# A change to a kernel

A Trainium2 kernel in raw Bass. Each change is traced through the code before it is run; then its result is given, and at the end why.

## The inputs

From the reference program:

~~~python
D_MODEL = 2048
BATCH = 1
SEQ = 1024
DEPTH = 1
DEC_BATCH = 8
DEC_SEQ = 1
PAST_LEN = 1024
PAGE_SIZE = 128
N_META = 16
POOL_WINDOWS = (2, 4, 8, 16)
N_POOL_GROUPS = len(POOL_WINDOWS)
POOL_W = D_MODEL // 2
POOL_GROUP = POOL_W // N_POOL_GROUPS
POOL_PAD = max(POOL_WINDOWS) - 1
ATTN_W = D_MODEL // 2
HEAD_DIM = 128
N_HEADS = ATTN_W // HEAD_DIM
N_KV_HEADS = 2
GQA_GROUP = N_HEADS // N_KV_HEADS
N_IDX_HEADS = 16
IDX_DIM = 64
TOPK_MAX = 256
Q_BLOCK = 128
D_MIX = POOL_W + ATTN_W
SPLIT_WIDTHS = (POOL_W, POOL_W, N_HEADS * HEAD_DIM, N_KV_HEADS * HEAD_DIM, N_KV_HEADS * HEAD_DIM,
                ATTN_W, N_IDX_HEADS * IDX_DIM, IDX_DIM, N_IDX_HEADS)
D_IN_PROJ = sum(SPLIT_WIDTHS)
RMS_EPS = 1e-6
kernel_name = 'hymba_pool_dsa_alibi_step'
_drawn_inputs = setup_inputs
def setup_inputs(seed: int = 0) -> dict:
    key = jax.random.key(seed)
    ks = jax.random.split(key, 14)
    n_pages = PAST_LEN // PAGE_SIZE
    n_used = DEC_BATCH * n_pages
    n_phys = n_used + max(1, n_used // 4)
    nrm = jax.random.normal
    page_table = jax.random.permutation(ks[0], n_phys)[:n_used].reshape(DEC_BATCH, n_pages).astype(jnp.int32)
    return {
        'x_prompt': nrm(ks[1], (BATCH, SEQ, D_MODEL), jnp.float32),
        'x_sample': nrm(ks[2], (DEC_BATCH, DEC_SEQ, D_MODEL), jnp.float32),
        'cache_k': nrm(ks[3], (DEPTH, n_phys, PAGE_SIZE, N_KV_HEADS, HEAD_DIM), jnp.float32),
        'cache_v': nrm(ks[4], (DEPTH, n_phys, PAGE_SIZE, N_KV_HEADS, HEAD_DIM), jnp.float32),
        'cache_idx_k': nrm(ks[5], (DEPTH, n_phys, PAGE_SIZE, IDX_DIM), jnp.float32),
        'state_pool': nrm(ks[6], (DEPTH, DEC_BATCH, POOL_PAD, POOL_W), jnp.float32),
        'page_table': page_table,
        'meta_tokens': nrm(ks[7], (N_META, D_MODEL), jnp.float32),
        'norm_g': 1.0 + 0.1 * nrm(ks[8], (DEPTH, D_MODEL), jnp.float32),
        'w_in': nrm(ks[9], (DEPTH, D_MODEL, D_IN_PROJ), jnp.float32) * D_MODEL ** -0.5,
        'w_pool': nrm(ks[10], (DEPTH, N_POOL_GROUPS, POOL_GROUP, POOL_GROUP), jnp.float32) * POOL_GROUP ** -0.5,
        'pool_scale': 1.0 + 0.1 * nrm(ks[11], (DEPTH, POOL_W), jnp.float32),
        'w_out': nrm(ks[12], (DEPTH, D_MIX, D_MODEL), jnp.float32) * D_MIX ** -0.5,
        'final_norm_g': 1.0 + 0.1 * nrm(ks[13], (D_MODEL,), jnp.float32),
    }
def setup_inputs(seed=0):
    import zlib
    import numpy as np
    out = dict(_drawn_inputs(seed))
    spreads = {}
    factors = {}
    for name, (base, spread) in spreads.items():
        noise = np.random.default_rng([zlib.crc32(name.encode()), seed]).standard_normal(out[name].shape)
        drawn = base * np.exp(spread * noise) if base else spread * noise
        out[name] = jnp.asarray(drawn.astype(out[name].dtype))
    for name, factor in factors.items():
        out[name] = (out[name] * factor).astype(out[name].dtype)
    return out
~~~

## The kernel

This version passes the check below. Parts that the changes do not touch are left out, as marked.

~~~python
from contextlib import ExitStack
import concourse.bass as bass
import numpy as np
from concourse import mybir
F32 = mybir.dt.float32
F32R = mybir.dt.float32r
I32 = mybir.dt.int32
ALU = mybir.AluOpType
ACT = mybir.ActivationFunctionType
AX = mybir.AxisListType
D = 2048
META, SEQ, NSAMP = 16, 1024, 8
L = META + SEQ
T = L + NSAMP
NTILE = -(-T // 128)
TAIL = L - 128 * (NTILE - 1)
POOLW, GROUP, PAD = 1024, 256, 15
HEADS, KVH, HD = 8, 2, 128
IH, ID = 16, 64
PAST, PAGE, NPAGES = 1024, 128, 8
# ... lines 21 to 23 left out
C_U, C_ZP, C_Q, C_K, C_V, C_ZA, C_QI, C_KI, C_WI = np.cumsum(
    [0, POOLW, POOLW, HEADS * HD, KVH * HD, KVH * HD, HEADS * HD, IH * ID, ID]).tolist()
DIN = C_WI + IH
KT = D // 128
HALF = KT // 2
NMAIN = C_QI // 128
NQI = IH * ID // 128
# ... lines 31 to 36 left out
BANK = 512
# ... lines 38 to 48 left out
def cols_of(i):
    return 128 if i < NTILE - 1 else T - 128 * i
# ... lines 51 to 56 left out
K_ID, K_TQ, K_ESEL, K_ONEB, K_SLOPE, K_TOKEN, K_CINV, K_STATE, K_S = np.cumsum(
    [0, 128, NTILE, 128, 8, 1, TAIL, 4 * 16, 4 * 8]).tolist()
K_ALL = K_S + L
# ... lines 60 to 78 left out
def build(nc, io):
# ... lines 80 to 82 left out
    w_out, fin_g, consts = io["w_out"], io["final_norm_g"], io["consts"]
    proj = nc.dram_tensor("proj_scratch", (DIN, T), F32, kind="Internal").ap()
# ... lines 85 to 93 left out
    with ExitStack() as top:
        def sem(name):
            return top.enter_context(nc.semaphore(name))
        def sb(name, shape, dt=F32, ctx=top):
            return ctx.enter_context(nc.sbuf_tensor(name, shape, dt))
        ps = top.enter_context(nc.psum_tensor("ps", [128, 8, BANK], F32))
        psf = ps[:, :, :].rearrange("p b c -> p (b c)")
        cst = sb("cst", [128, K_S])
        ident = cst[:, K_ID:K_ID + 128]
        pages = sb("pages", [1, NSAMP * NPAGES], I32)
        with ExitStack() as c1:
            wslot = sb("wslot", [128, 4, NPAGES, KVH * HD], F32, c1)
# ... lines 106 to 108 left out
        with ExitStack() as c1:
            with ExitStack() as c2:
                skt1 = sb("skt1", [128, 4, PAST], F32, c2)
            akh = sb("akh", [128, KVH, L], F32R, c1)
            akl = sb("akl", [128, KVH, L], F32R, c1)
            kvtok = sb("kvtok", [128, NTILE, 2 * KVH * HD], F32, c1)
# ... lines 115 to 121 stand in the diff
            vnew0 = sb("vnew0", [1, NSAMP // 2 * KVH * HD], F32, c1)
            with ExitStack() as c2:
                prob = sb("prob", [128, NPROB, 4, L], F32, c2)
            with ExitStack() as c2:
                head0 = sb("head0", [128, 4 * L - NPAGES * KVH * HD], F32, c2)
                vslot3 = sb("vslot3", [128, NPAGES, KVH * HD], F32, c2)
                head1 = sb("head1", [128, 4 * L - NPAGES * KVH * HD], F32, c2)
                vslot6 = sb("vslot6", [128, NPAGES, KVH * HD], F32, c2)
                head2 = sb("head2", [128, 4 * L - NPAGES * KVH * HD], F32, c2)
                vslot7 = sb("vslot7", [128, NPAGES, KVH * HD], F32, c2)
        with ExitStack() as c1:
            oparts = sb("oparts", [128, KT, 2, T], F32R, c1)
            ohi, olo = oparts[:, :, 0, :], oparts[:, :, 1, :]
        with ExitStack() as c1:
            late = sb("late", [128, 2 * KT, T], F32, c1)
        ahi = sb("ahi", [128, KT, T], F32R)
        alo = sb("alo", [128, KT, T], F32R)
# ... lines 139 to 176 left out
        with ExitStack() as c1:
# ... lines 178 to 181 left out
            pu = sb("pu", [128, 2, T], F32, c1)
            pt = sb("pt", [128, 2, T], F32, c1)
            with ExitStack() as c2:
                pz = sb("pz", [128, 2, T], F32, c2)
            ulast = sb("ulast", [128, POOLW // 128, PAD + NSAMP], F32, c1)
            ulrow = sb("ulrow", [PAD + NSAMP, POOLW], F32, c1)
            strow = sb("strow", [NSAMP * PAD, POOLW], F32, c1)
        with ExitStack() as c1:
            with ExitStack() as c2:
# ... lines 191 to 197 stand in the diff
            zsamp = sb("zsamp", [128, HEADS, NSAMP], F32, c1)
            ast = sb("ast", [128, 3, NPROB, 4], F32, c1)
            sfold = sb("sfold", [128, 3], F32, c1)
            osamp = sb("osamp", [128, HEADS, NSAMP], F32, c1)
            vtail = sb("vtail", [128, KVH, T - 128 * (NTILE - 1)], F32, c1)
            kin = sb("kin", [128, KVH, T], F32, c1)
# ... lines 204 to 208 left out
        vin = wraw[:, 0:2, :, :].rearrange("p g k n -> p g (k n)")
# ... lines 210 to 212 left out
        S = {}
# ... lines 214 to 233 left out
        B_MAIN = 1 + NQI
        B_OUT = B_MAIN + NMAIN
# ... lines 236 to 249 left out
        def load_half(q, n, s, src, width=128, add1=0, guard=True):
            p = pair(n)
            if guard:
                q.wait_ge(S["w_lo"], 2 * before(n) + s + 1 + 4 * add1)
# ... lines 254 to 256 left out
        def load_block(q, n, src, width=128, i=None, guard=True):
            for s in range(2):
                load_half(q, n, s, src, width, 0 if i is None else i, guard)
        def split_hi(act, n, s, width=128, i=None, first=False):
            p = pair(n)
            add1, add4 = (0, 0) if i is None else (i, 4 * i)
            act.wait_ge(S[f"w_in{2 * p + s}"], 16 * loads(n) + 16 * add1)
            if not first:
                act.wait_ge(S["w_used"], 2 * n + s - 1 + add4)
            hi = whi if n else khi0
            nc.scalar.activation(hi[:, s, :, 0:width], wraw[:, 2 * p + s, :, 0:width],
                                 ACT.Copy).then_inc(S["w_hi"], 1)
        def split_lo(dve, n, s, width=128, i=None):
# ... lines 270 to 273 left out
            nc.vector.tensor_tensor(lo[:, s, :, 0:width], wraw[:, 2 * p + s, :, 0:width],
                                    hi[:, s, :, 0:width].bitcast(F32), ALU.subtract).then_inc(S["w_lo"], 1)
        def project(pe, n, width=128, i=None, first=False):
            add2, add4 = (0, 0) if i is None else (2 * i, 4 * i)
            if not first:
                pe.wait_ge(S["evac"], before(n) + 1 + add2)
            for s in range(2):
                pe.wait_ge(S["w_lo"], 2 * n + s + 1 + add4)
                for a in range(s * HALF, s * HALF + HALF):
                    last = step(n, a, width)
                last.then_inc(S["w_used"], 1)
# ... lines 285 to 344 left out
        def step_among(pe, n, a):
            if a == 0:
                pe.wait_ge(S["evac"], before(n) + 1)
            if a % HALF == 0:
                pe.wait_ge(S["w_lo"], 2 * n + a // HALF + 1)
            last = step(n, a)
            if a % HALF == HALF - 1:
                last.then_inc(S["w_used"], 1)
# ... lines 353 to 409 left out
        def load_pages(q, src, dst, b, half, arrived):
            first = half * NPAGES // 2
            for k, page in enumerate(page_ids(q, b, first, NPAGES // 2)):
                q.dma_start(dst[:, first + k, :], src[0, bass.ds(page, 1), :, :, :].rearrange("o s d e -> (o s) (d e)")
                            ).then_inc(S[arrived], 16)
        def load_keys(q, b, half):
            if b == 6:
# ... lines 417 to 424 stand in the diff
                q.wait_ge(S["sk_turned"], 4 * 3 + b - 4 + 1)
            load_pages(q, cv, value_slot(b), b, half, f"cv_in{half}" if b < 4 else f"cv{half}_in{b}")
        def slope(h):
            return 2.0 ** -(h + 1)
        def quarter(i, r):
            nb = i + 1
            return range(r * nb // 4, (r + 1) * nb // 4)
        def evacuate(act, n, width=128, i=None, func=None, first=False, stored=True, scale=1.0):
            p = parity(n)
            add1, add4 = (0, 0) if i is None else (i, 4 * i)
            act.wait_ge(S["w_used"], 2 * n + 2 + add4)
            if not first and stored:
                act.wait_ge(S[f"stored{p}"], 16 * (uses(n) - 1) + 16 * add1)
            f = func or ACT.Copy
            b = 3 * pair(n)
            if 1 <= n <= NQI:
                nc.scalar.activation(stage[:, p, RANKED:T].rearrange("p (c t) -> p c t", c=2),
                                     ps[:, b:b + 2, 0:RANKED_CHUNKS[0][1]], f, scale=scale).then_inc(S["evac"], 1)
                return
            if chunks_of(n) is SPOKEN_CHUNKS:
                nc.scalar.activation(stage[:, p, META:T].rearrange("p (c t) -> p c t", c=3),
                                     ps[:, b:b + 3, 0:THIRD], f, scale=scale).then_inc(S["evac"], 1)
                return
            nc.scalar.activation(stage[0:width, p, 0:700].rearrange("p (c t) -> p c t", c=2),
                                 ps[0:width, b:b + 2, 0:350], f, scale=scale)
            nc.scalar.activation(stage[0:width, p, 700:T], ps[0:width, b + 2, 0:T - 700],
                                 f, scale=scale).then_inc(S["evac"], 1)
        def store_block(act, n, dst, width=128, i=None):
            p = parity(n)
            add2 = 0 if i is None else 2 * i
            act.wait_ge(S["evac"], n + 1 + add2)
            t0 = RANKED if 1 <= n <= NQI else 0
            act.dma_start(dst[:, t0:T], stage[0:width, p, t0:T]).then_inc(S[f"stored{p}"], 16)
        ATILES = [8, 7, 6, 5, 4, 3, 2, 1, 0]
        AUNITS = [(i, g) for i in ATILES for g in range(KVH)]
        NHEAD = 4 * len(AUNITS)
        LAG = 7
        def back_blocks(k):
# ... lines 463 to 465 left out
            return [(v, j) for j in quarter(AUNITS[v][0], r)]
# ... lines 467 to 470 left out
        sout = head0[:, 0:2 * PAST].rearrange("p (a c) -> p a c", a=2)[:, :, 0:KVH * HD]
# ... lines 472 to 476 left out
        OPERAND_ORDER = [2, 3, 0, 1] + list(range(4, KT))
        def sample_out(b):
            at = 32 * (b % 4)
# ... lines 480 to 485 stand in the diff
            if i in SOFF:
                return score_of(i)
            return dist01[:, 128 * (i * (i + 1) // 2):128 * (i * (i + 1) // 2) + keys_of(i)]
        def page_ids(q, b, first=0, count=NPAGES):
            at = b * NPAGES + first
            _, ids = nc.values_load_multi_w_load_instructions(
                pages[0:1, at:at + count], engines=[q.engine], min_val=0, max_val=NPHYS - 1)
            return ids
        @block.sync
        def _(sp):
            sp.dma_start(cst[:, :], consts[:, 0:K_S]).then_inc(S["cst_in"], 16)
            sp.dma_start(pages[:, :], ptab.rearrange("(o b) k -> o (b k)", o=1)).then_inc(S["pages_in"], 16)
            for i in range(NTILE):
                if i >= 3:
                    sp.wait_ge(S["x_turned"], 4 * (i - 2))
                for r0, n, src in x_parts(i):
                    sp.dma_start(xt[r0:r0 + n, i % 3, :], src).then_inc(S[f"x_in{i % 3}"], 16)
# ... lines 503 to 508 left out
            sp.wait_ge(S["w_lo"], 1)
# ... lines 510 to 523 left out
            for r in range(2):
                sp.dma_start(relub[64 * r:64 * r + 64, :], proj[C_KI:C_WI, 0:L]).then_inc(S["kiraw_in"], 16)
# ... lines 526 to 540 left out
            with nc.allow_non_contiguous_dma(reason="128 single weights"):
                for h in range(2):
                    for m in range(IH // 2):
                        w = C_WI + IH // 2 * h + m
                        sp.dma_start(wlast[TAIL * m:TAIL * m + TAIL, h:h + 1],
                                     proj[w:w + 1, L - TAIL:L].rearrange("o t -> t o")).then_inc(S["wlast_in"], 16)
# ... lines 547 to 551 left out
            with nc.allow_non_contiguous_dma(reason="128 single weights"):
                for b in range(NSAMP):
                    sp.dma_start(wcol[16 * b:16 * b + 16, :], proj[C_WI:DIN, L + b:L + b + 1]).then_inc(S["wcol_in"], 16)
            def load_new_keys(j):
                if j:
                    sp.wait_ge(S["slogits"], j)
                with nc.allow_non_contiguous_dma(reason="one new key"):
                    for b in range(2):
                        sp.dma_start(ikt[64 * b:64 * b + 64, PAST:PAST + 1],
                                     proj[C_KI:C_WI, L + 2 * j + b:L + 2 * j + b + 1]).then_inc(S["ikn_in"], 16)
# ... lines 562 to 573 left out
            for s in range(2):
                load_main_half(B_MAIN + NX + 1, s)
# ... lines 576 to 581 left out
                sp.dma_start(io["new_pool_sample"][0, b, 0:PAD - 1, :], state[0, b, 1:PAD, :]).then_inc(S["outs"], 16)
            for s in range(2):
                load_main_half(B_MAIN + NX + 2, s)
            first = B_MAIN + NX + 3
# ... lines 586 to 600 stand in the diff
                if s >= 2:
# ... lines 602 to 607 stand in the diff
                sp.dma_start(zin[:, s % 2, :, 0:c], proj[C_ZA:C_QI, 128 * i:128 * i + c].rearrange("(h p) t -> p h t", p=128)
                             ).then_inc(S[f"az_in{s % 2}"], 16)
# ... lines 610 to 623 stand in the diff
                             kvtok[:, 0:NTILE - 1, cols]).then_inc(S["kv_out"], 16)
                sp.dma_start(io[f"new_{name}_prompt"][0, 0, full:L].rearrange("t g d -> t (g d)"),
                             kvtok[0:TAIL, NTILE - 1, cols]).then_inc(S["kv_out"], 16)
                sp.dma_start(io[f"new_{name}_sample"][0, :, 0].rearrange("b g d -> b (g d)"),
                             kvtok[TAIL:TAIL + NSAMP, NTILE - 1, cols]).then_inc(S["kv_out"], 16)
            sp.wait_ge(S["ak_lo"], 1)
            sp.wait_ge(S["knew_kept"], 1)
            for half, new in enumerate((vnew0, vnew1)):
                r = TAIL + NSAMP // 2 * half
                sp.dma_start(new[0:1, :].rearrange("o (b c) -> o b c", b=NSAMP // 2),
                             kvtok[r:r + NSAMP // 2, NTILE - 1, KVH * HD:2 * KVH * HD]).then_inc(S["vnew_in"], 16)
            load_q(2)
            for u, (i, g) in enumerate(AUNITS):
                sp.wait_ge(S["gated"], u + 1)
# ... lines 638 to 654 left out
                if u == len(AUNITS) - 2:
                    sp.wait_ge(S["p_turned"], blocks_to(len(AUNITS)))
# ... lines 657 to 666 left out
            def load_early_x(t):
                for r0, n, src in x_parts(t):
                    sp.dma_start(fh6[r0:r0 + n, t, :], src).then_inc(S["fx_in"], 16)
            for k in range(6, KT):
                if k == POOLW // 128:
# ... lines 672 to 676 left out
                    for p in range(2):
                        sp.wait_ge(S[f"o_stored{p}"], 16 * len(AUNITS[p::2]))
# ... lines 679 to 694 left out
            for u in range(2, UNITS):
                c = 128 * (u % NOUT)
                load_block(sp, B_OUT + u, w_out[0, :, c:c + 128])
                if u == NOUT + 2:
                    sp.wait_ge(S["w_used"], 2 * (B_OUT + NOUT))
# ... lines 700 to 706 left out
            for at, t in enumerate(LATE_TILES):
                sp.wait_ge(S["f_done"], 6 + at + 1)
# ... lines 709 to 716 left out
        def _(act):
            def turned_hi(i):
                for q in range(4):
                    act.wait_ge(S["x_turned"], 4 * i + q + 1)
                    c = cols_of(i)
                    nc.scalar.activation(ahi[:, 4 * q:4 * q + 4, 128 * i:128 * i + c],
                                         ps[:, TBANKS[q], :].rearrange("p (k t) -> p k t", k=4)[:, :, 0:c],
                                         ACT.Copy).then_inc(S["a_hi"], 1)
# ... lines 725 to 754 left out
            nc.scalar.activation(khi[:, :], relub[:, :], ACT.Copy).then_inc(S["ki_hi"], 1)
            def query_hi(n):
# ... lines 757 to 761 left out
                nc.scalar.activation(index_queries(n, 0, 128), qraw[:, :, 0:c], ACT.Copy).then_inc(S["q_hi"], 1)
# ... lines 763 to 779 left out
            for what, *x in samples_order():
                if what == "step":
                    step_act(act, *x)
                if what == "turn":
# ... lines 784 to 787 left out
                    nc.scalar.activation(ikt[:, 0:PAST], psf[:, 3072:3072 + PAST], ACT.Copy).then_inc(S["ik_copied"], 1)
            B_GRP = B_MAIN + 2 * (POOLW // 128)
# ... lines 790 to 802 left out
            nc.scalar.activation(ulrow[:, :], psf[0:PAD + NSAMP, 3072:4096], ACT.Copy).then_inc(S["ul_kept"], 1)
            act.wait_ge(S["st_summed"], 1)
            nc.scalar.activation(sst[:, :, :], psf[:, 3072:3072 + 64].rearrange("p (c b) -> p c b", b=NSAMP),
                                 ACT.Copy).then_inc(S["st_kept"], 1)
# ... lines 807 to 809 left out
            def pool_group(g, i2, func, first=False, heads=None):
                for q in range(4):
# ... lines 812 to 817 left out
                    if q == 0:
                        if not first:
                            act.wait_ge(S["p_gated"], g)
                            act.wait_ge(S["p_stored"], g * 16)
                        act.wait_ge(S["ul_out"], 32)
                        nc.scalar.activation(psg[:, :], psc[:, bass.ds(g * 2, 2)], ACT.Copy).then_inc(S["psg_kept"], 1)
# ... lines 824 to 830 left out
                for x in range(6):
# ... lines 832 to 834 left out
                    nc.scalar.activation(pt[:, m, t0:t0 + tn], ps[:, 6 + x % 2, 0:tn], ACT.Identity,
                                         scale=psg[:, m:m + 1]).then_inc(S["p_scaled"], 1)
            groups = POOLW // GROUP
# ... lines 838 to 842 left out
            for q in range(4):
# ... lines 844 to 846 left out
                r0 = (n - B_MAIN) * 128
                store_block(act, n, proj[r0:r0 + 128, :])
                split_hi(act, n + 1, 1)
                if q == 0:
                    g = groups - 1
                    act.wait_ge(S["p_gated"], g)
                    act.wait_ge(S["p_stored"], g * 16)
                    act.dma_start(pu[:, :, :], proj[g * GROUP:(g + 1) * GROUP, :].rearrange("(c p) t -> p c t", p=128)
                                  ).then_inc(S["p_in"], 16)
                    act.dma_start(pz[:, :, :], proj[C_ZP + g * GROUP:C_ZP + (g + 1) * GROUP, :]
# ... lines 857 to 859 left out
            for x in range(6):
                m, c = divmod(x, 3)
                t0, tn = CHUNKS[c]
# ... lines 863 to 891 stand in the diff
                    i = AUNITS[v][0]
                    act.wait_ge(S["p_turned"], t + 1)
                    if t >= 2:
                        act.wait_ge(S["pv_mm"], t - 1)
                    kn = min(128, L - 128 * j)
                    w = 4 * rows_of(i)
                    nc.scalar.activation(pts[0:kn, t % 2, 0:w], ps[0:kn, 5 + t % 2, 0:w], ACT.Copy
                                         ).then_inc(S["pt_copied"], 1)
# ... lines 900 to 905 stand in the diff
                    act.wait_ge(S["amax"], k)
                    x = prob_of(u)[0:n, r, 0:w]
                    h = 4 * AUNITS[u][1] + r
                    nc.scalar.activation(x, x, ACT.Exp, bias=ast[0:n, 0, u % NPROB, r:r + 1], scale=slope(h),
                                         accum_out=ast[0:n, 1, u % NPROB, r:r + 1]).then_inc(S["aexp"], 1)
                if k % 2 and 3 <= k < NHEAD + 2:
                    u, r = divmod(k - 2, 4)
                    n, w = rows_of(AUNITS[u][0]), keys_of(AUNITS[u][0])
# ... lines 914 to 919 stand in the diff
            for m in range(0, NSAMP * KVH, 2):
                act.wait_ge(S["sk_turned"], m + 1)
                if m >= 8:
                    act.wait_ge(S["sqk"], m // 4 - 1)
                nc.scalar.activation(turned_keys(m), psf[:, 0:PAST], ACT.Copy).then_inc(S["sk_copied0"], 1)
# ... lines 925 to 929 left out
            for s in range(2):
                split_hi(act, B_OUT, s)
# ... lines 932 to 940 left out
            act.wait_ge(S["o_stored0"], 16 * len(AUNITS[0::2]))
            nc.scalar.activation(sptnew, ps[0:1, 2, 0:128], ACT.Copy).then_inc(S["spt_copied0"], 1)
# ... lines 943 to 953 left out
            def out_evacuate(u):
                n = B_OUT + u
                p, b = parity(n), 3 * pair(n)
                act.wait_ge(S["w_used"], 2 * n + 2)
# ... lines 958 to 961 left out
                nc.scalar.activation(to, banks_, ACT.Copy).then_inc(S["evac"], 1)
# ... lines 963 to 1010 left out
            nc.scalar.activation(x, x, ACT.Copy, scale=fst[:, 9, t:t + 1]).then_inc(S["f_act"], 1)
# ... lines 1012 to 1015 left out
        def _(dve):
# ... lines 1017 to 1022 left out
            def turned_lo(i):
                for q in range(4):
# ... lines 1025 to 1027 left out
                    nc.vector.tensor_tensor(alo[:, 4 * q:4 * q + 4, out],
                                            ps[:, TBANKS[q], :].rearrange("p (k t) -> p k t", k=4)[:, :, 0:c],
                                            ahi[:, 4 * q:4 * q + 4, out].bitcast(F32),
                                            ALU.subtract).then_inc(S["a_lo"], 1)
# ... lines 1032 to 1069 left out
            nc.vector.tensor_tensor(klo[:, :], relub[:, :], khi[:, :].bitcast(F32),
                                    ALU.subtract).then_inc(S["ki_lo"], 1)
            def query_lo(n):
# ... lines 1073 to 1078 left out
                nc.vector.tensor_tensor(low, qraw[64:128, :, 0:c], low.bitcast(F32), ALU.subtract).then_inc(S["q_lo"], 1)
# ... lines 1080 to 1161 left out
            blocks = B_OUT - first
# ... lines 1163 to 1169 left out
            dve.wait_ge(S["spos_in"], 16)
            for t in TOPK_TILES:
                n = 128 if t < NTILE - 1 else 40
                x = score_of(t)[0:n, :]
                chain(nc.vector.tensor_scalar(x, x, (NEG_TAKEN + NEG_MASK) / 2, NEG_BIAS, ALU.is_gt, ALU.mult))
                chain(nc.vector.scalar_tensor_tensor(out=x, in0=x, scalar=cst[0:n, K_TQ + t:K_TQ + t + 1],
                                                     in1=spos[0:n, 0:keys_of(t)], op0=ALU.add, op1=ALU.add))
# ... lines 1177 to 1185 stand in the diff
                nc.vector.tensor_tensor(ql[:, s % 2, :, 0:c], qin[:, s % 2, :, 0:c],
                                        qh[:, s % 2, :, 0:c].bitcast(F32), ALU.subtract).then_inc(S["aq_lo"], 1)
# ... lines 1188 to 1197 stand in the diff
                n, w = rows_of(i), keys_of(i)
                dve.wait_ge(S["aexp"], 4 * u + r + 1)
                inverse = nc.vector.reciprocal(ast[0:n, 2, u % NPROB, r:r + 1], ast[0:n, 1, u % NPROB, r:r + 1])
# ... lines 1201 to 1206 left out
            def gate(u):
                i, g = AUNITS[u]
# ... lines 1209 to 1216 left out
                nc.vector.tensor_tensor(osb[:, u % 2, :, 0:n],
                                        ps[:, out_bank(u), 0:4 * n].rearrange("p (h t) -> p h t", h=4),
                                        zin[:, qbuf(u), 4 * g:4 * g + 4, 0:n], ALU.mult).then_inc(S["gated"], 1)
            for k in range(NHEAD):
                u, r = divmod(k, 4)
                i, g = AUNITS[u]
# ... lines 1223 to 1229 left out
                nc.vector.tensor_tensor_reduce(x, dist_of(i)[0:n, :], psf[0:n, o:o + w], 1.0, NEG_TAKEN, ALU.add,
                                               ALU.max, peak).then_inc(S["abias"], 1)
                dve.wait_ge(S["abias"], k + 1)
# ... lines 1233 to 1238 stand in the diff
                    gate(u - 3)
                if k == 32:
                    chain(nc.vector.memset(qz[:, :, :], 0.0))
                    for m in range(NSAMP * KVH):
                        b, kv = sample_turn(m)
                        at = 8 * (b // 4) + 4 * kv
                        x = nc.vector.tensor_copy(qz[:, m, at:at + 4], qsamp[:, 4 * kv:4 * kv + 4, b])
                    x.then_inc(S["qz_made"], 1)
            normalize(len(AUNITS) - 1, 2)
            normalize(len(AUNITS) - 1, 3)
            gate(len(AUNITS) - 3)
            gate(len(AUNITS) - 2)
            gate(len(AUNITS) - 1)
            def operand_lo(n):
                k = OPERAND_ORDER[n]
                dve.wait_ge(S["o_hi"], n + 1)
                nc.vector.tensor_tensor(olo[:, k, :], orow[:, 3 - n % 4, :], ohi[:, k, :].bitcast(F32),
                                        ALU.subtract).then_inc(S["o_lo"], 1)
# ... lines 1257 to 1279 left out
            for half in range(2):
                for g in range(KVH):
                    heads, mates = slice(4 * g, 4 * g + 4), slice(4 * half, 4 * half + 4)
                    at = 128 * (KVH * half + g)
# ... lines 1284 to 1292 left out
            def add_residual(u):
# ... lines 1294 to 1303 left out
                a, at = n // 4, slice(128 * (n % 4), 128 * (n % 4) + 128)
# ... lines 1305 to 1363 left out
        def _(pe):
            pe.wait_ge(S["cst_in"], 16)
            for i in range(NTILE):
# ... lines 1367 to 1378 left out
                if i == 3:
                    pe.wait_ge(S["w_lo"], 2)
                if i in (5, 6):
                    pe.wait_ge(S["w_lo"], i - 2)
# ... lines 1383 to 1393 left out
            for n in (0, 1):
                for a in range(KT):
                    last = step(n, a, WIDTH0 if n == 0 else 128, chunks=[2 - n])
                    if a % HALF == HALF - 1:
                        last.then_inc(S["w_used"], 1)
            pe.wait_ge(S["evac"], 1)
            for i in range(NTILE):
                n = cols_of(i)
                at = 3072 + 80 * i if i < 6 else 3584 + 80 * (i - 6)
# ... lines 1403 to 1409 left out
            for what, *x in indexer_order():
# ... lines 1411 to 1419 left out
                if u == 0:
                    pe.wait_ge(S["evac"], B_MAIN)
# ... lines 1422 to 1425 left out
                if o % BANK:
                    whole, rest = [(w % BANK + BANK * b, BANK) for b in range(w // BANK)], [(0, w % BANK)]
                else:
                    whole = [x for x in banks(w) if x[0] < 2 * BANK]
                    rest = [x for x in banks(w) if x[0] >= 2 * BANK]
# ... lines 1431 to 1496 left out
            B_GRP = B_MAIN + 2 * (POOLW // 128)
            def pool_group(g, first, i2):
# ... lines 1499 to 1502 left out
                for x in range(6):
# ... lines 1504 to 1507 left out
                    else:
                        pe.wait_ge(S["p_scaled"], g * 6 + x - 1)
                    for k in range(2):
                        last = nc.tensor.matmul(ps[:, 6 + x % 2, 0:tn], pw[:, k, 128 * m:128 * m + 128],
                                                pu[:, k, t0:t0 + tn], start=k == 0, stop=k == 1)
                    last.then_inc(S["p_mm"], 1)
            with pe.Fori(0, 2) as g:
                pool_group(g, B_GRP, g * 2)
            for g in range(2, POOLW // GROUP):
                pool_group(g, B_GRP + 4 * g, None)
            with pe.Fori(0, (B_OUT - B_GRP - 16) // 2) as i:
                project(pe, B_GRP + 16, i=i)
# ... lines 1520 to 1548 stand in the diff
                pieces = banks(w) if o % BANK == 0 else [(BANK * b + w % BANK, BANK) for b in range(w // BANK)]
                rest = [x for x in pieces if x[1] < BANK] if w > 2 * BANK else []
                if o % BANK:
                    rest = [(0, w % BANK)]
                for part in ([x for x in pieces if x not in rest], rest):
# ... lines 1554 to 1559 stand in the diff
                last.then_inc(S["aqk"], 1)
            def weighted(t, v, j):
                i, g = AUNITS[v]
                n = rows_of(i)
                kn = min(128, L - 128 * j)
                pe.wait_ge(S["pt_copied"], t + 1)
                if j == 0 and v > 1:
                    pe.wait_ge(S["gated"], v - 1)
                if j == 0 and v == 1:
                    pe.wait_ge(S["abias"], 4 * KVH)
                nc.tensor.matmul(ps[:, out_bank(v), 0:4 * n], kvtok[0:kn, j, 256 + 128 * g:256 + 128 * g + 128],
                                 pts[0:kn, t % 2, 0:4 * n], start=j == 0, stop=j == i).then_inc(S["pv_mm"], 1)
            def turn_block(t, v, j):
                i, g = AUNITS[v]
                n = rows_of(i)
                kn = min(128, L - 128 * j)
                if j == 0:
                    pe.wait_ge(S["normed0"], 2 * v + 2)
                    pe.wait_ge(S["normed1"], 2 * v + 2)
                if t >= 2:
                    pe.wait_ge(S["pt_copied"], t - 1)
                for h in range(4):
                    last = nc.tensor.transpose(ps[0:kn, 5 + t % 2, n * h:n * h + n],
                                               prob_of(v)[0:n, h, 128 * j:128 * j + kn], ident[0:n, 0:n])
                last.then_inc(S["p_turned"], 1)
            t, waiting = 0, None
            for k in range(NHEAD + LAG):
                blocks = [(t + m, v, j) for m, (v, j) in enumerate(back_blocks(k))]
                t += len(blocks)
                for block in blocks[0:1]:
# ... lines 1590 to 1595 stand in the diff
                    turn_block(*block)
                    weighted(*blocks[m])
                waiting = blocks[-1] if blocks else None
            if waiting:
# ... lines 1600 to 1624 left out
            pe.wait_ge(S["pt_copied"], blocks_to(len(AUNITS)))
            pe.wait_ge(S["gated"], len(AUNITS) - 1)
# ... lines 1627 to 1651 left out
            pe.wait_ge(S["evac"], before(B_OUT) + 1)
            pe.wait_ge(S["w_lo"], 2 * B_OUT + 1)
# ... lines 1654 to 1658 left out
            pe.wait_ge(S["gated"], len(AUNITS))
            nc.tensor.transpose(ps[0:1, 2, 0:128], sprob[:, PAST:PAST + 1], ident).then_inc(S["sp_turned"], 1)
# ... lines 1661 to 1664 left out
            for half in range(2):
                for part in range(2):
                    if half == 0:
                        pe.wait_ge(S[f"cv_in{part}"], 16 * 4 * NPAGES // 2)
                        continue
                    for b in range(4, NSAMP):
                        pe.wait_ge(S[f"cv{part}_in{b}"], 16 * NPAGES // 2)
# ... lines 1672 to 1681 left out
            for half in range(2):
                for g in range(KVH):
                    at = 128 * (KVH * half + g)
                    last = nc.tensor.transpose(ps[:, 7, at:at + 128], sout[:, half, 128 * g:128 * g + 128], ident)
            last.then_inc(S["so_turned"], 1)
            def turn_h(u):
                n = B_OUT + u
                pe.wait_ge(S["evac"], n + 1)
# ... lines 1690 to 1700 left out
            for u in range(UNITS):
                n = B_OUT + u
                pe.wait_ge(S["evac"], before(n) + 1)
                for s in range(2):
                    pe.wait_ge(S["w_lo"], 2 * n + s + 1)
# ... lines 1706 to 1709 left out
                    last.then_inc(S["w_used"], 1)
            turn_h(UNITS - 1)
        @block.gpsimd
        def _(pool):
# ... lines 1714 to 1750 left out
            for g in range(POOLW // GROUP):
# ... lines 1752 to 1754 left out
                for c in range(2):
                    u = pu[:, c, :]
                    a, b = pt[:, 0, :], pt[:, 1, :]
                    src, dst, step = u, a, 1
                    while step < w:
                        nc.gpsimd.tensor_copy(dst[:, 0:step], src[:, 0:step])
                        chain(nc.gpsimd.tensor_tensor(dst[:, step:L], src[:, step:L], src[:, 0:L - step], ALU.add))
                        src, dst, step = dst, (b if dst is a else a), 2 * step
                    nc.gpsimd.tensor_tensor(src[:, 0:16], src[:, 0:16], cst[:, K_CINV + 16 * g:K_CINV + 16 * g + 16], ALU.mult)
                    nc.gpsimd.tensor_scalar(src[:, 16:L], src[:, 16:L], 1.0 / w, None, ALU.mult)
                    chain(nc.gpsimd.tensor_tensor(dst[:, 0:NSAMP], sst[:, 2 * g + c, :], u[:, L:T], ALU.add))
                    chain(nc.gpsimd.tensor_scalar(dst[:, 0:NSAMP], dst[:, 0:NSAMP], 1.0 / w, None, ALU.mult))
                    nc.gpsimd.tensor_tensor(u[:, 0:L], src[:, 0:L], u[:, 0:L], ALU.subtract)
                    chain(nc.gpsimd.tensor_tensor(u[:, L:T], dst[:, 0:NSAMP], u[:, L:T], ALU.subtract))
                nc.gpsimd.engine_nop().then_inc(S["p_mixed"], 1)
                pool.wait_ge(S["p_scaled"], 6 * (g + 1))
                nc.gpsimd.tensor_tensor(pz[:, :, :], pz[:, :, :], pt[:, :, :], ALU.mult).then_inc(S["p_gated"], 1)
                pool.wait_ge(S["p_gated"], g + 1)
                pool.dma_start(mixt[GROUP * g:GROUP * (g + 1), :].rearrange("(c p) t -> p c t", p=128), pz[:, :, :]
                               ).then_inc(S["p_stored"], 16)
            for t in range(FIRST_TOPK):
                pool.wait_ge(S["dist_made"], FIRST_TOPK)
# ... lines 1777 to 1783 stand in the diff
            pool.wait_ge(S["p_turned"], blocks_to(len(AUNITS)))
            for b in (0, 1, 2, 3, 6, 7, 4, 5):
                load_values(pool, b, 1)
            pool.wait_ge(S["fg_in"], 16)
            for q in range(3):
                pool.wait_ge(S["squared"], 24 + 3 * (q + 1))
                for t in LATE_TILES:
                    n = cols_of(t)
# ... lines 1792 to 1795 left out
_OUTS = [("y_prompt", (1, SEQ, D)), ("y_sample", (NSAMP, 1, D)),
         ("new_k_prompt", (1, 1, L, KVH, HD)), ("new_v_prompt", (1, 1, L, KVH, HD)),
# ... lines 1798 to 1800 left out
def kernel(**inputs):
# ... lines 1802 to 1806 left out
    io = {n: nc.dram_tensor(n, a.shape, mybir.dt.from_np(a.dtype), kind="ExternalInput").ap()
          for n, a in arrays.items()}
    for n, shape in _OUTS:
        io[n] = nc.dram_tensor(n, shape, F32, kind="ExternalOutput").ap()
    build(nc, io)
    r = _run(nc, [arrays], core_ids=[0])
    return tuple(r.results[0][n] for n, _ in _OUTS)
~~~

## The check

Each version is built for the chip and then run in the instruction-level simulator with its race detector on. The run must end, and the outputs must be finite and agree with the reference within bounds. A version can fail by a data race, a semaphore race, a deadlock, NaN or inf, wrong values, a read of memory that it has not written, or a refusal by the build. The simulator fills memory that was never written with NaN and refuses most reads of bytes that still belong to an earlier tile.

## Change 1, to the kernel above

~~~diff
--- before.py
+++ after.py
@@ -115,7 +115,7 @@
             pts = sb("pts", [128, 2, BANK], F32, c1)
             with ExitStack() as c2:
                 vslot = sb("vslot", [128, 3, NPAGES, KVH * HD], F32, c2)
-            qin = sb("qin", [128, 2, HEADS, 128], F32, c1)
+            zin = sb("zin", [128, 2, HEADS, 128], F32, c1)
             qh = sb("qh", [128, 2, HEADS, 128], F32R, c1)
             ql = sb("ql", [128, 2, HEADS, 128], F32R, c1)
             slot = sb("slot", [128, 2, NPAGES, KVH * HD], F32, c1)
@@ -191,7 +191,7 @@
                 vnew1 = sb("vnew1", [1, NSAMP // 2 * KVH * HD], F32, c2)
             spos = sb("spos", [128, L], F32, c1)
             dist01 = sb("dist01", [128, 3 * 128], F32, c1)
-            zin = sb("zin", [128, 2, HEADS, 128], F32, c1)
+            qin = sb("qin", [128, 2, HEADS, 128], F32, c1)
             osb = sb("osb", [128, 2, 4, 128], F32, c1)
             knew = sb("knew", [128, KVH, NSAMP], F32, c1)
             qsamp = sb("qsamp", [128, HEADS, NSAMP], F32, c1)
@@ -417,8 +417,9 @@
                 for n in (B_OUT - 2, B_OUT - 1):
                     q.wait_ge(S[f"stored{parity(n)}"], 16 * uses(n))
             if b == 7:
-                q.wait_ge(S["ak_lo"], 1)
+                q.wait_ge(S["ak_lo"], KVH)
                 q.wait_ge(S["knew_kept"], 1)
+                q.wait_ge(S["kv_turned"], len(TURNS))
             load_pages(q, ck, key_slot(b), b, half, f"ck_in{half}")
         def load_values(q, b, half):
             if b in (4, 5):
@@ -480,6 +481,22 @@
             return ps[at:at + 32, 5 + b // 4, 0:KVH * HD]
         def out_bank(u):
             return 7 if u % 2 == 0 else 2
+        TURNS = [(kv, i) for kv in (1, 0) for i in range(0, NTILE, 2)]
+        DVE_TURNS = (4, 6, 8)
+        ACT_TURNS = tuple(x for x in range(len(TURNS)) if x not in DVE_TURNS)
+        def turn_bank(x):
+            return (6, 7, 5)[x % 3]
+        def turn_kept(eng, x):
+            if x in DVE_TURNS:
+                eng.wait_ge(S["kvtok_kept1"], DVE_TURNS.index(x) + 1)
+            else:
+                eng.wait_ge(S["kvtok_kept0"], ACT_TURNS.index(x) + 1)
+        def turned_rows(x):
+            kv, i = TURNS[x]
+            c = slice(kv * KVH * HD, (kv + 1) * KVH * HD)
+            if i == NTILE - 1:
+                return kvtok[0:cols_of(i), i, c], ps[0:cols_of(i), turn_bank(x), 0:KVH * HD]
+            return kvtok[:, i:i + 2, c], ps[:, turn_bank(x), :].rearrange("p (i c) -> p i c", i=2)
         def blocks_to(u):
             return sum(i + 1 for i, _ in AUNITS[:u])
         def dist_of(i):
@@ -586,15 +603,6 @@
             with sp.Fori(0, (B_OUT - first) // 2) as i:
                 for n in (first, first + 1):
                     load_block(sp, n, w_in[0, :, bass.ds(i * 256 + 128 * (n - B_MAIN), 128)], i=i)
-            sp.wait_ge(S["p_stored"], 16 * 4)
-            sp.dma_start(spos[:, :], consts[:, K_S:K_ALL]).then_inc(S["spos_in"], 16)
-            sp.dma_start(kin[:, :, :], proj[C_K:C_V, :].rearrange("(b p) t -> p b t", p=128)).then_inc(S["kin_in"], 16)
-            sp.wait_ge(S["w_lo"], 2 * (B_OUT - 1))
-            last = 128 * (NTILE - 1)
-            sp.dma_start(vin[:, :, :], proj[C_V:C_ZA, 0:last].rearrange("(b p) t -> p b t", p=128)).then_inc(S["vin_in"], 16)
-            sp.dma_start(vtail[:, :, :], proj[C_V:C_ZA, last:T].rearrange("(b p) t -> p b t", p=128)
-                         ).then_inc(S["vin_in"], 16)
-            sp.wait_ge(S["w_used"], 2 * B_OUT)
             def load_q(s):
                 i = ATILES[s]
                 c = cols_of(i)
@@ -602,6 +610,17 @@
                     sp.wait_ge(S["aq_lo"], s - 1)
                 sp.dma_start(qin[:, s % 2, :, 0:c], proj[C_Q:C_K, 128 * i:128 * i + c].rearrange("(h p) t -> p h t", p=128)
                              ).then_inc(S[f"aq_in{s % 2}"], 16)
+            sp.wait_ge(S["p_stored"], 16 * 4)
+            sp.dma_start(spos[:, :], consts[:, K_S:K_ALL]).then_inc(S["spos_in"], 16)
+            sp.dma_start(kin[:, :, :], proj[C_K:C_V, :].rearrange("(b p) t -> p b t", p=128)).then_inc(S["kin_in"], 16)
+            load_q(0)
+            load_q(1)
+            sp.wait_ge(S["w_lo"], 2 * (B_OUT - 1))
+            last = 128 * (NTILE - 1)
+            sp.dma_start(vin[:, :, :], proj[C_V:C_ZA, 0:last].rearrange("(b p) t -> p b t", p=128)).then_inc(S["vin_in"], 16)
+            sp.dma_start(vtail[:, :, :], proj[C_V:C_ZA, last:T].rearrange("(b p) t -> p b t", p=128)
+                         ).then_inc(S["vin_in"], 16)
+            sp.wait_ge(S["w_used"], 2 * B_OUT)
             def load_z(s):
                 i = ATILES[s]
                 c = cols_of(i)
@@ -610,14 +629,12 @@
             def load_operand(n):
                 k = OPERAND_ORDER[n]
                 sp.dma_start(orow[:, 3 - n % 4, :], mixt[128 * k:128 * k + 128, :]).then_inc(S[f"o_in{n % 4}"], 16)
-            load_q(0)
-            load_q(1)
             for n in (B_OUT - 2, B_OUT - 1):
                 sp.wait_ge(S[f"stored{parity(n)}"], 16 * uses(n))
             load_z(0)
             load_z(1)
-            sp.wait_ge(S["kvtok_kept0"], (NTILE + 1) // 2)
-            sp.wait_ge(S["kvtok_kept1"], NTILE // 2)
+            sp.wait_ge(S["kvtok_kept0"], len(ACT_TURNS))
+            sp.wait_ge(S["kvtok_kept1"], len(DVE_TURNS))
             for kv, name in ((0, "k"), (1, "v")):
                 cols = slice(kv * KVH * HD, (kv + 1) * KVH * HD)
                 sp.dma_start(io[f"new_{name}_prompt"][0, 0, 0:full].rearrange("(t p) g d -> p t (g d)", p=128),
@@ -863,29 +880,35 @@
                 act.wait_ge(S["p_mm"], g * 6 + x + 1)
                 nc.scalar.activation(pt[:, m, t0:t0 + tn], ps[:, 6 + x % 2, 0:tn], ACT.Identity,
                                      scale=psc[:, g * 2 + m:g * 2 + m + 1]).then_inc(S["p_scaled"], 1)
-            for n in range(B_GRP + 4 * groups, B_OUT):
-                if n + 1 < B_OUT:
-                    split_hi(act, n + 1, 0)
+            for n in range(B_GRP + 4 * groups, B_OUT - 1):
+                split_hi(act, n + 1, 0)
                 evacuate(act, n, func=ACT.Silu)
                 r0 = (n - B_MAIN) * 128
                 store_block(act, n, proj[r0:r0 + 128, :])
-                if n + 1 < B_OUT:
-                    split_hi(act, n + 1, 1)
-            act.wait_ge(S["kin_in"], 16)
-            act.wait_ge(S["w_used"], 2 * B_OUT)
-            nc.scalar.activation(akh[:, :, :], kin[:, :, 0:L], ACT.Copy).then_inc(S["ak_hi"], 1)
+                split_hi(act, n + 1, 1)
             def query_parts(s):
                 act.wait_ge(S[f"aq_in{s % 2}"], 16 * (s // 2 + 1))
                 if s >= 2:
                     act.wait_ge(S["aqk"], 8 * (s - 1))
                 c = cols_of(ATILES[s])
                 nc.scalar.activation(qh[:, s % 2, :, 0:c], qin[:, s % 2, :, 0:c], ACT.Copy).then_inc(S["aq_hi"], 1)
+            def key_hi(g):
+                nc.scalar.activation(akh[:, g, :], kin[:, g, 0:L], ACT.Copy).then_inc(S["ak_hi"], 1)
+            def keep_turned(x):
+                act.wait_ge(S["kv_turned"], x + 1)
+                out, src = turned_rows(x)
+                nc.scalar.activation(out, src, ACT.Copy).then_inc(S["kvtok_kept0"], 1)
+            act.wait_ge(S["kin_in"], 16)
+            act.wait_ge(S["w_used"], 2 * B_OUT)
             query_parts(0)
+            key_hi(0)
+            n = B_OUT - 1
+            evacuate(act, n, func=ACT.Silu)
+            key_hi(1)
+            store_block(act, n, proj[128 * (n - B_MAIN):128 * (n - B_MAIN) + 128, :])
             nc.scalar.activation(knew[:, :, :], kin[:, :, L:T], ACT.Copy).then_inc(S["knew_kept"], 1)
-            for i in range(0, NTILE, 2):
-                n = cols_of(i)
-                act.wait_ge(S["kv_turned"], i + 1)
-                nc.scalar.activation(kvtok[0:n, i, :], ps[0:n, i % 6, :], ACT.Copy).then_inc(S["kvtok_kept0"], 1)
+            keep_turned(0)
+            keep_turned(1)
             t = 0
             for k in range(NHEAD + LAG):
                 for v, j in back_blocks(k):
@@ -900,6 +923,8 @@
                     t += 1
                 if k < NHEAD and k % (4 * KVH) == 4 * KVH - 3 and k // (4 * KVH) + 1 < NTILE:
                     query_parts(k // (4 * KVH) + 1)
+                if k == 1:
+                    keep_turned(2)
                 if 1 <= k <= NHEAD:
                     u, r = divmod(k - 1, 4)
                     n, w = rows_of(AUNITS[u][0]), keys_of(AUNITS[u][0])
@@ -914,6 +939,10 @@
                     act.wait_ge(S["inverse"], (k - 1) // 2)
                     x = prob_of(u)[0:n, r, 0:w]
                     nc.scalar.activation(x, x, ACT.Copy, scale=ast[0:n, 2, u % NPROB, r:r + 1]).then_inc(S["normed1"], 1)
+                if k in (2, 4, 6):
+                    keep_turned(k + 1)
+                if k == 6:
+                    keep_turned(9)
             def operand_hi(n):
                 act.wait_ge(S[f"o_in{n % 4}"], 16 * (n // 4 + 1))
                 nc.scalar.activation(ohi[:, OPERAND_ORDER[n], :], orow[:, 3 - n % 4, :], ACT.Copy).then_inc(S["o_hi"], 1)
@@ -1177,9 +1206,10 @@
             for t in range(FIRST_TOPK):
                 nc.vector.tensor_scalar(dist_of(t), spos[:, 0:keys_of(t)], cst[:, K_TQ + t:K_TQ + t + 1], None,
                                         ALU.add).then_inc(S["dist_made"], 1)
-            dve.wait_ge(S["ak_hi"], 1)
-            nc.vector.tensor_tensor(akl[:, :, :], kin[:, :, 0:L], akh[:, :, :].bitcast(F32),
-                                    ALU.subtract).then_inc(S["ak_lo"], 1)
+            def key_rest(g):
+                dve.wait_ge(S["ak_hi"], g + 1)
+                nc.vector.tensor_tensor(akl[:, g, :], kin[:, g, 0:L], akh[:, g, :].bitcast(F32),
+                                        ALU.subtract).then_inc(S["ak_lo"], 1)
             def query_rest(s):
                 dve.wait_ge(S["aq_hi"], s + 1)
                 c = cols_of(ATILES[s])
@@ -1188,10 +1218,7 @@
             dve.wait_ge(S["aq_in0"], 16)
             nc.vector.tensor_copy(qsamp[:, :, :], qin[:, 0, :, TAIL:TAIL + NSAMP])
             query_rest(0)
-            for i in range(1, NTILE, 2):
-                n = cols_of(i)
-                dve.wait_ge(S["kv_turned"], i + 1)
-                nc.vector.tensor_copy(kvtok[0:n, i, :], ps[0:n, i % 6, :]).then_inc(S["kvtok_kept1"], 1)
+            key_rest(0)
             dve.wait_ge(S["dist_masked"], FIRST_TOPK)
             def normalize(u, r):
                 i, g = AUNITS[u]
@@ -1233,6 +1260,12 @@
                 nc.vector.tensor_scalar(peak, peak, -slope(4 * g + r), None, ALU.mult).then_inc(S["amax"], 1)
                 if k >= 2:
                     normalize(*divmod(k - 2, 4))
+                if k == 1:
+                    key_rest(1)
+                if k in (3, 5, 6):
+                    x = DVE_TURNS[(3, 5, 6).index(k)]
+                    dve.wait_ge(S["kv_turned"], x + 1)
+                    nc.vector.tensor_copy(*turned_rows(x)).then_inc(S["kvtok_kept1"], 1)
                 if g == KVH - 1 and r == 2 and u // KVH + 1 < NTILE:
                     query_rest(u // KVH + 1)
                 if r == 0 and u >= 3:
@@ -1520,29 +1553,33 @@
                 project(pe, B_GRP + 17, i=i)
             pe.wait_ge(S["kin_in"], 16)
             pe.wait_ge(S["vin_in"], 32)
-            for i in range(NTILE):
-                n = cols_of(i)
-                if i == 0:
-                    pe.wait_ge(S["evac"], B_OUT - 1)
-                if i == 3:
+            pe.wait_ge(S["p_scaled"], 24)
+            def turn_rows(x):
+                kv, i = TURNS[x]
+                if x == 2:
                     pe.wait_ge(S["evac"], B_OUT)
-                if i >= 6:
-                    pe.wait_ge(S[f"kvtok_kept{i % 2}"], (i - 6) // 2 + 1)
-                for b in range(2 * KVH):
-                    at = slice(128 * i, 128 * i + n)
-                    src = kin[:, b, at] if b < KVH else vin[:, b - KVH, at] if i < NTILE - 1 else vtail[:, b - KVH, :]
-                    last = nc.tensor.transpose(ps[0:n, i % 6, 128 * b:128 * b + 128], src, ident)
+                if x >= 3:
+                    turn_kept(pe, x - 3)
+                for m in range(i, min(i + 2, NTILE)):
+                    for b in range(KVH):
+                        at = slice(128 * m, 128 * m + cols_of(m))
+                        src = kin[:, b, at] if kv == 0 else vin[:, b, at] if m < NTILE - 1 else vtail[:, b, :]
+                        c = 256 * (m - i) + 128 * b
+                        last = nc.tensor.transpose(ps[0:cols_of(m), turn_bank(x), c:c + 128], src, ident)
                 last.then_inc(S["kv_turned"], 1)
-            pe.wait_ge(S["kvtok_kept0"], (NTILE + 1) // 2)
-            pe.wait_ge(S["kvtok_kept1"], NTILE // 2)
-            pe.wait_ge(S["ak_lo"], 1)
-            pe.wait_ge(S["p_scaled"], 24)
+            turn_rows(0)
+            turn_rows(1)
+            pe.wait_ge(S["evac"], B_OUT - 1)
             def scores(k):
                 u, r = divmod(k, 4)
                 i, g = AUNITS[u]
                 n, w = rows_of(i), keys_of(i)
-                if g == 0 and r == 0:
+                if g == 0 and r == 0 and k:
                     pe.wait_ge(S["aq_lo"], u // KVH + 1)
+                if k == 1:
+                    pe.wait_ge(S["evac"], B_OUT)
+                if u == 1 and r == 0:
+                    pe.wait_ge(S["ak_lo"], KVH)
                 if k >= 2:
                     pe.wait_ge(S["abias"], k - 1)
                 o = score_bank(k, w)
@@ -1554,6 +1591,12 @@
                     if part is rest and rest and k:
                         pe.wait_ge(S["abias"], k)
                     for q, m in ((qh, akh), (qh, akl), (ql, akh)):
+                        if k == 0 and part is not rest:
+                            if m is akl:
+                                pe.wait_ge(S["ak_lo"], 1)
+                            else:
+                                pe.wait_ge(S["ak_hi"], 1)
+                                pe.wait_ge(S["aq_lo" if q is ql else "aq_hi"], 1)
                         for c, cw in part:
                             last = nc.tensor.matmul(psf[0:n, o + c:o + c + cw], q[:, qbuf(u), 4 * g + r, 0:n],
                                                     m[:, g, c:c + cw], start=m is akh and q is qh, stop=q is ql)
@@ -1590,6 +1633,10 @@
                     turn_block(*block)
                 if k < NHEAD:
                     scores(k)
+                if k < 7:
+                    turn_rows(k + 2)
+                if k == 6:
+                    turn_rows(9)
                 if waiting:
                     weighted(*waiting)
                 for m, block in enumerate(blocks[1:]):
@@ -1777,7 +1824,7 @@
                 nc.gpsimd.affine_select(out=dist_of(t), in_=dist_of(t), compare_op=ALU.is_ge, fill=NEG_BIAS,
                                         base=128 * t, pattern=[[-1, keys_of(t)]], channel_multiplier=1
                                         ).then_inc(S["dist_masked"], 1)
-            pool.wait_ge(S["kv_turned"], NTILE)
+            pool.wait_ge(S["kv_turned"], (NTILE + 1) // 2)
             pool.wait_ge(S["pages_in"], 16)
             for b in range(NSAMP):
                 load_keys(pool, b, 1)
~~~

### Trace

1. The hunks, in order.
 - Allocation: `zin` and `qin` swap places (8192 B per partition each).
 - `load_keys`, b == 7: waits become `ak_lo` KVH and `kv_turned` `len(TURNS)`.
 - New helpers: `TURNS` (10 entries), `DVE_TURNS` (4, 6, 8), `turn_bank` over PSUM banks 6, 7, 5, and `turn_kept`, `turned_rows`.
 - SP: `load_q(0)` and `load_q(1)` move up behind `p_stored`. The kvtok waits become 7 and 3.
 - ACT: block B_OUT-1 leaves the loop, `key_hi` goes per group, and `keep_turned` is spread over the head loop (k = 1, 2, 4, 6).
 - DVE: `key_rest` goes per group, and three turn copies sit at k = 3, 5, 6.
 - PE: `turn_rows` 0 and 1 come before the heads, 2 to 9 inside k = 0..6. `scores(0)` gets finer waits.
 - Pool: `kv_turned` 5 in place of 9.

2. New place of `qin`. Its bytes belonged to the pooling buffers, with `spos` and `kin` in the same region. SP loads it behind `sp.wait_ge(S["p_stored"], 16 * 4)`, the guard that `kin` has. Is the q data in DRAM by then? NMAIN = 4608/128 = 36, so the q rows are blocks B_OUT-20..-13. Loading block B_OUT-1 already needs late `w_lo` values; those follow ACT's later `split_hi`, which sits behind `evacuate` with its `stored` waits on much older blocks. The q rows are stored. `vnew1` alone stands in c2 and takes 4096 B under `spos` (4160 B), so it does not reach `qin`.

3. `zin` in qin's old place is loaded behind `w_used` 2*B_OUT, the wait that `load_q` had there, and behind both `stored` waits. Reuse of `qin` by s = 2 waits `aq_lo` 1, which comes after the `qsamp` copy on DVE. Nothing is open here.

4. Semaphore counts. ACT keeps 0, 1 before the loop, 2 at k=1, 3 at k=2, 5 at k=4, then 7 and 9 at k=6. That is 7, matching `len(ACT_TURNS)` and the index order. DVE keeps 4, 6, 8 at k = 3, 5, 6, which is 3. PE runs 0 and 1, then k+2 for k = 0..6 (2..8), then 9: ten increments.

5. Does anything hang?
 - `scores(0)` waits `ak_hi` 1, `aq_hi` 1, `ak_lo` 1, `aq_lo` 1; ACT runs `query_parts(0)` and `key_hi(0)` first, and DVE runs `query_rest(0)` and `key_rest(0)` before its loop.
 - `turn_rows(2)` and `scores(1)` wait `evac` B_OUT, which ACT issues before `keep_turned(0)`.
 - ACT's `keep_turned(3)` at k=2 needs the turn after `scores(1)`; `keep_turned(9)` at k=6 needs the turn after `scores(6)`, whose `turn_kept(6)` is DVE step 5.
 - DVE step 8 needs exp 6 from ACT step 7, after those keeps, and the PE needs only abias 5 for `scores(6)`.
 
 No cycle appears.

6. Keys and other readers. `scores(4)` is behind `ak_lo` KVH, fed by `key_rest(1)` at DVE step 1. Pool's `kv_turned` 5 covers the five V turns (x = 0..4), the readers of `vin` and `vtail`; slot 7 waits for all ten. V rows of `kvtok` are read by `weighted`; PE itself waits for x = 0..4 through `turn_kept(x-3)` at x = 3..7, so they are in place before k=7.

7. PSUM banks before the heads. Turns 0 and 1 use banks 6 and 7 behind `p_scaled` 24. `vin` takes wraw's pair 0 once block B_OUT-2 is split, so that block has pair 0 and banks 0-2, and B_OUT-1 has banks 3-5. Turn 2 (bank 5) waits `evac` B_OUT. `scores(0)` runs behind `evac` B_OUT-1. `score_bank` is left out, so its choice is not shown.

8. PSUM banks at the end of the turns. Within the turns, x waits for x-3, which has the same bank. The last three turns are x=7 in bank 7, x=8 in bank 5, x=9 in bank 6. Who waits for their copies before the next writers of those banks? `weighted` into bank 7 (u=0) waits `pt_copied` 1, which ACT issues in a later step than `keep_turned(7)`. Closed.

9. Bank 5: the next writer is `turn_block` with t=0, `ps[0:kn, 5 + t % 2, ...]`. The body of `back_blocks` is left out, but the loops end at NHEAD+LAG with LAG = 7, so the first block falls at k=7. At k=7 `turn_block` comes before `scores(7)`. Its waits for t=0, j=0 are `normed0` ≥ 2 and `normed1` ≥ 2; `t >= 2` does not hold. Heads 0 and 2 are normalized at DVE steps 2 and 4. Head 3's reciprocal comes from DVE step 5's `normalize`, then ACT step 5 gives `normed1` = 2.
 The copy of x=8 is issued at DVE step 6: `if k in (3, 5, 6)` gives index 2, `DVE_TURNS[2]` = 8. It stands behind step 6's reduce, its `amax` and `normalize(4)`, which needs exp 4.

10. Has PE any other view of DVE step 6? `scores(6)` waits abias 5 and, for its rest, 6 (DVE step 5 at most). `turn_rows(8)` waits `turn_kept(5)`, which is ACT. `turn_rows(9)` waits `turn_kept(6)`, so `kvtok_kept1` ≥ 2, reached at step 5. Nothing on PE asks for `kvtok_kept1` ≥ 3; only SP does. So PE may transpose head 0 of unit 0 into bank 5 while DVE has yet to read, or is reading, `ps[:, 5, :]` for x=8. Even were the first block at k=8, `scores(7)` would bring only abias 7, and step 6's copy follows abias 7 on DVE.

11. Bank 6 is similar. `turn_block` with t=1 follows `scores(7)`, whose waits are abias 6 and 7, and precedes `weighted` of t=0 and its `pt_copied`. ACT's `keep_turned(9)` at step 6 is covered by neither. The passing code made PE wait for all `kvtok_kept0` and `kvtok_kept1` before the heads; the diff removes those two lines, and `turn_kept(x-3)` replaces them only for x = 0..6.

12. Weight of it. The Trainium skill's PSUM page says that the chip does not arbitrate two engines on one bank and quadrant, and raises `PSUM_COLLISION`. Here a TensorE write and a VectorE read of the same bytes in bank 5 have no ordering semaphore on any schedule; the ScalarE read of bank 6 is the second such pair. Wrong K rows could follow on some schedules, but the race detector should meet the unordered pair first. No hang, space problem or unwritten read was found. The forecast is a data race on PSUM banks 5 and 6 at the first probability transposes.

Verdict before the run: it fails with a data race (chance of passing: 8 in 100).

### Result

The version failed with a data race.

~~~text
PsumBankConflict: PSUM bank conflict (core 0): PE WRITE(ps) and the earlier Activation READ(ps) both use PSUM bank 6, partitions 0-31, and nothing orders them: the earlier instruction is Activation instruction #427 and engine PE is only synchronized with Activation instructions through #424.
Prior Instruction I-3095 : ACT Activation wait:S[kv_turned]>=10 out=[dt.float32@kvtok_set+4096:[[4608, 24], [1, 256]]] in=[dt.float32@ps_set+3072:[[4096, 24], [1, 256]], 0, 1, 0] func=ActivationFunctionType.Copy  update:S[kvtok_kept0]++1
Current Instruction I-10963 :  PE Matmult out=[dt.float32@ps_set+3072:[[4096, 128], [1, 16]]] in=[dt.float32@cst_set:[[386, 16], [1, 16]], dt.float32@prob_set+128:[[12480, 16], [1, 128]]] start_tensor_calc=True stop_tensor_calc=True is_transpose=True tile_size=(32, 128) tile_position=(0, 0) 
~~~

## Trying a fix

Step 11 found this fault. The Activation READ of bank 6 is `keep_turned(9)` (kv_turned>=10, instruction #427); the PE WRITE is `turn_block` with t=1, synchronized only through #424. Step 9's bank 5 pair is the same slip. Each transpose has to wait for its bank's copy.

~~~diff
--- before.py
+++ after.py
@@ -1622,4 +1622,6 @@
                 if t >= 2:
                     pe.wait_ge(S["pt_copied"], t - 1)
+                else:
+                    turn_kept(pe, 8 + t)
                 for h in range(4):
                     last = nc.tensor.transpose(ps[0:kn, 5 + t % 2, n * h:n * h + n],
~~~

For t=0 the PE now waits `kvtok_kept1` 3, the copy of x=8 from bank 5; for t=1 it waits `kvtok_kept0` 7, the copy of x=9 from bank 6. Both copies need only turns and scores that PE issues up to k=6, so no cycle should arise. Bank 7 stays behind `pt_copied`. The remaining risk is a second fault in the left-out score banks or buffer reuse, hidden until now. Chance of passing: 82 in 100.

The patched version failed with a data race.

~~~text
RaceCondition: Single-core race (core 0)
WRITE(vslot) without proper synchronization with prior op READ(zin) which is DVE instruction #1168, but this WRITE is only synchronized with DVE instructions through #1167. The current op is SDMA packets on SWDGE queue 0 (qPoolDynamic) engines 0,1,2,3,4,5,6,7,8,9,10,11,12,13,14,15 (#74 on engine 0).
Prior Instruction I-5458 : DVE TensorTensor wait:S[o_stored1]>=112 out=[dt.float32@osb_set+512:[[1024, 128], [1, 512]]] in=[dt.float32@ps_set+1024:[[4096, 128], [1, 512]], dt.float32@zin_set+1536:[[2048, 128], [1, 512]]] op=AluOpType.mult  update:S[gated]++1
[cut]
~~~

### A second try, on top of the first

The first fault is gone and another that it hid now shows; the message is cut after the prior instruction. `vslot` takes 24576 B, exactly the bytes of `zin`, `qh` and `ql` after the swap. The DVE READ is `gate(15)`: o_stored1>=112, bank 2, `zin` offset 1536 for buffer 1, group 1. Pool's `load_values(pool, b, 1)` fills the upper half of slot 0, likely `vslot`'s start, behind `p_turned` alone. That covered `qin`, whose readers end with the scores, but the gates read `zin` after the transposes. The line that put `zin` there set it off. SP has the same slip at `u == len(AUNITS) - 2`: likely it loads the lower halves there, with only `gated` 17 known, while `gate(17)` reads `zin` buffer 0. Both queues have to wait for all gates; this keeps the swap.

~~~diff
--- before.py
+++ after.py
@@ -672,4 +672,5 @@
                 if u == len(AUNITS) - 2:
                     sp.wait_ge(S["p_turned"], blocks_to(len(AUNITS)))
+                    sp.wait_ge(S["gated"], len(AUNITS))
                     for b in range(3):
                         load_values(sp, b, 0)
@@ -1832,4 +1833,5 @@
                 load_keys(pool, b, 1)
             pool.wait_ge(S["p_turned"], blocks_to(len(AUNITS)))
+            pool.wait_ge(S["gated"], len(AUNITS))
             for b in (0, 1, 2, 3, 6, 7, 4, 5):
                 load_values(pool, b, 1)
~~~

With `gated` 18 counted, every read of `zin` ends before either queue writes `vslot`. `gate(17)` needs only the store of unit 15, which SP passed one turn earlier, and the last `weighted`, which waits for `gated` 16; so the early wait on SP should close no cycle. The risk lies in the left-out SP lines: a store or load that the last gates need, placed behind the new wait, would deadlock, or another reuse of the swapped bytes may show. Chance of passing: 77 in 100.

The patched version passed the check.

The run confirms that both reported races are gone; it does not test SP's `gated` wait or the bank 5 wait alone, and the patched version was not run on a chip. The faults are cured with more order than needed: Pool holds every value load behind the last gates, though `zin` covers one slot, giving up that overlap. The context of the patch shows that SP loads the lower halves of samples 0 to 2 there. Which slot each sample gets, and when SP stores unit 15, rest on left-out lines.

## Why change 1 failed

Two engines that use one PSUM bank and quadrant must be ordered, as the Trainium skill's PSUM page has it. Before the change PE waited for all turn copies ahead of the heads, so no bank came to its next writer unread. A chip would be exposed too: an overlap there raises `PSUM_COLLISION` and mostly gives wrong reads, and PE could overwrite K rows not yet copied.

The second fault has its own rule: bytes used again belong to the earlier buffer until its last reader is done, and the new writer has to be ordered after that reader, directly or through a later event. Before the change `vslot` lay over `qin`, `qh` and `ql`, which the gates do not read, so `p_turned` was enough; the gates read `zin` later than that.

The trace in hindsight. The forecast of a data race on banks 5 and 6 was right, and step 11 decided it with the bank 6 pair. Its place after `scores(7)` rests on the left-out `back_blocks`. Step 10's bank 5 pair is unordered by the printed waits, but no message named it; the patched version orders it.

False: step 3, "Nothing is open here." `zin` lies under the first 8192 B of `vslot`, one value slot, and the second run met the race there. Step 12's forecast did not have it either.

Step 5, "the PE needs only abias 5 for `scores(6)`", omits the 6 that step 10 adds for its rest; that makes no cycle.

To carry over. When one up-front wait is split into per-buffer waits, list the last user of each PSUM bank and find the wait of the next writer outside the rotation. When two buffers swap places, check what else is laid over the new place until the last read.
